# A change to a kernel

A Trainium2 kernel in raw Bass for eight cores. Each change is traced through the code before it is run; then its result is given, and at the end why.

## The inputs

From the reference program:

~~~python
D_MODEL = 1024
BATCH = 16
SEQ = 4096
DEPTH = 1
GRID_W = 64
CTX_LEN = 256
POOL_WIDTH = 512
POOL_WINDOWS = (2, 4, 8, 16)
POOL_GROUPS = len(POOL_WINDOWS)
POOL_GC = POOL_WIDTH // POOL_GROUPS
N_HEADS = 16
N_KV_HEADS = 4
GROUP = N_HEADS // N_KV_HEADS
HEAD_DIM = 64
ATTN_WIDTH = N_HEADS * HEAD_DIM
KV_WIDTH = N_KV_HEADS * HEAD_DIM
WINDOW = 128
Q_BLOCK = 128
ROPE_BASE = 10000.0
ROPE_AXIS_DIM = HEAD_DIM // 2
EPS = 1e-6
NEG_INF = -1e30
SPLITS = (POOL_WIDTH, POOL_WIDTH, ATTN_WIDTH, KV_WIDTH, KV_WIDTH, ATTN_WIDTH, 2 * D_MODEL)
IN_WIDTH = POOL_WIDTH * 2 + ATTN_WIDTH * 2 + KV_WIDTH * 2 + 2 * D_MODEL
K_OFF = 2 * POOL_WIDTH + ATTN_WIDTH
V_OFF = K_OFF + KV_WIDTH
kernel_name = "hybrid_pool_window_gqa_dit_block"
def setup_inputs(seed: int = 0) -> dict:
    key = jax.random.key(seed)
    ks = jax.random.split(key, 16)
    f32 = jnp.float32
    nrm = lambda k, shp, s: jax.random.normal(k, shp, f32) * s
    return {
        "x": nrm(ks[0], (BATCH, SEQ, D_MODEL), 1.0),
        "c": nrm(ks[1], (BATCH, D_MODEL), 1.0),
        "ctx": nrm(ks[2], (BATCH, CTX_LEN, D_MODEL), 1.0),
        "c_ctx": nrm(ks[3], (D_MODEL,), 1.0),
        "w_mod": nrm(ks[4], (DEPTH, D_MODEL, 3 * D_MODEL), 0.5 * D_MODEL ** -0.5),
        "b_mod": nrm(ks[5], (DEPTH, 3 * D_MODEL), 0.02),
        "norm_pre_g": 1.0 + nrm(ks[6], (DEPTH, D_MODEL), 0.05),
        "norm_post_g": 1.0 + nrm(ks[7], (DEPTH, D_MODEL), 0.05),
        "w_in": nrm(ks[8], (DEPTH, D_MODEL, IN_WIDTH), D_MODEL ** -0.5),
        "pool_w": nrm(ks[9], (DEPTH, POOL_GROUPS, POOL_GC, POOL_GC), POOL_GC ** -0.5),
        "pool_scale": 0.5 + nrm(ks[10], (DEPTH, POOL_WIDTH), 0.1),
        "sink": nrm(ks[11], (DEPTH, N_HEADS), 0.5),
        "w_branch_a": nrm(ks[12], (DEPTH, POOL_WIDTH, D_MODEL), POOL_WIDTH ** -0.5),
        "w_branch_b": nrm(ks[13], (DEPTH, ATTN_WIDTH, D_MODEL), ATTN_WIDTH ** -0.5),
        "w_out": nrm(ks[14], (DEPTH, D_MODEL, D_MODEL), D_MODEL ** -0.5),
    }
~~~

## The kernel

This version passes the check below. Parts that the changes do not touch are left out, as marked.

~~~python
import numpy as np
from contextlib import ExitStack
import concourse.bass as bass
import concourse.mybir as mybir
from concourse.ap import AP
from concourse.bass_utils import run_bass_kernel_spmd
F32 = mybir.dt.float32
BF16 = mybir.dt.bfloat16
AF = mybir.ActivationFunctionType
ALU = mybir.AluOpType
D = 1024
NCORES = 8
BPC = 2
CTX = 256
EPS = 1e-6
BIG = 3.0e38
NWB = 11
POOL_WINDOWS = (2, 4, 8, 16)
ENGINES = ("pe", "act", "dve", "pool", "sp")
class Buf:
    __slots__ = ("name", "last_w", "readers", "excl", "touch")
    def __init__(self, name, excl=False):
        self.name = name
        self.last_w = None
        self.readers = []
        self.touch = 0
        self.excl = excl
class Tracker:
    def __init__(self):
        self.ops = {e: [] for e in ENGINES}
        self.count = {}
        self.known = {e: {} for e in ENGINES}
        self.snap = {}
        self.opn = 0
    def _need(self, eng, ev, waits):
        if ev is None:
            return
        key, val = ev
        if eng == "pe" and key == "pe":
            return
        if self.known[eng].get(key, 0) >= val:
            return
        if val > self.count.get(key, 0):
            raise RuntimeError(f"pending event {ev} needed by {eng}")
        waits[key] = max(waits.get(key, 0), val)
    def _apply_waits(self, eng, waits):
        kn = self.known[eng]
        for key, val in waits.items():
            if kn.get(key, 0) < val:
                kn[key] = val
            sn = self.snap.get((key, val))
            if sn:
                for k2, v2 in sn.items():
                    if kn.get(k2, 0) < v2:
                        kn[k2] = v2
    def emit(self, eng, fn, reads=(), writes=(), inc=True, dma_sem=None):
# ... lines 57 to 92 left out
    def barrier(self):
        allv = dict(self.count)
        for eng in ENGINES:
            waits = {}
            for key, val in allv.items():
                if val > 0 and self.known[eng].get(key, 0) < val:
                    if eng == "pe" and key == "pe":
                        continue
                    waits[key] = val
            self._apply_waits(eng, waits)
            if waits:
                self.ops[eng].append((sorted(waits.items()), None, None))
    def final_wait(self, eng, keys):
        waits = {k: self.count[k] for k in keys if self.count.get(k, 0) > 0}
        self._apply_waits(eng, waits)
        self.ops[eng].append((sorted(waits.items()), None, None))
    def replay_engine(self, eng, eobj, sems):
        for waits, fn, incspec in self.ops[eng]:
            for key, val in waits:
                eobj.wait_ge(sems[key], val)
            if fn is None:
                continue
            ins = fn(eobj)
            if incspec is not None:
                ins.then_inc(sems[incspec[0]], incspec[1])
def rope_tables(L):
    nt = L // 128
    t = np.arange(L)
    freqs = (10000.0 ** (-np.arange(16, dtype=np.float64) / 16.0)).astype(np.float32)
    out = np.zeros((128, 2, L), np.float64)
    for a, pos in enumerate((t // 64, t % 64)):
        ang = (freqs[:, None] * pos.astype(np.float32)[None, :]).astype(np.float32).astype(np.float64)
        for g in range(4):
            out[32 * g + 16 * a:32 * g + 16 * a + 16, 0] = np.cos(ang)
            out[32 * g + 16 * a:32 * g + 16 * a + 16, 1] = np.sin(ang)
    return np.ascontiguousarray(out.reshape(128, 2, nt, 128).transpose(2, 0, 1, 3).reshape(nt, 128, 256).astype(np.float32))
def edge_tables():
    out = np.ones((2, 4, 8), np.float64)
    for g, w in enumerate(POOL_WINDOWS):
        h = w // 2
        for c in range(8):
            if c < h:
                out[0, g, c] = w / (c + h)
            back = 8 - c
            if back < h:
                out[1, g, c] = w / (back + h)
    return np.ascontiguousarray(np.broadcast_to(out.reshape(1, 64), (128, 64)).astype(np.float32))
def mask_tables():
    kk = np.arange(128)[:, None]
    qq = np.arange(128)[None, :]
    m = np.zeros((128, 2, 128), np.float32)
    m[:, 0, :] = np.where(qq <= kk, BIG, 0.0)
    m[:, 1, :] = np.where(kk <= qq, BIG, 0.0)
    return m.reshape(128, 256)
def build_program(L, STOP=0):
    NT = L // 128
    nc = bass.Bass("TRN2", target_bir_lowering=False, dynamic_dma_scratch_size=2048)
    def din(name, shape):
        return nc.dram_tensor(name, list(shape), F32, kind="ExternalInput").ap()
    x_d = din("x", [BPC, L, D])
    ctx_d = din("ctx", [BPC, CTX, D])
# ... lines 154 to 170 left out
    y_d = nc.dram_tensor("y", [BPC, L, D], F32, kind="ExternalOutput").ap()
    ggs_d = nc.dram_tensor("gg_scr", [BPC, D], F32, kind="ExternalOutput").ap()
    tr = Tracker()
    E = tr.emit
    es = ExitStack()
    semkeys = list(ENGINES)
    def pstep(t):
        return t[:].ap[0][0]
    def view(t, off, dims):
        a = t[:]
        return AP(a.tensor, a.offset + off, [[a.ap[0][0], 128]] + [list(d) for d in dims])
    def pview(t, p0, pn, off, dims):
        a = t[p0:p0 + pn]
        return AP(a.tensor, a.offset + off, [[a.ap[0][0], pn]] + [list(d) for d in dims])
    with es:
        def view2(t):
            a = t[:].bitcast(BF16)
            return AP(a.tensor, a.offset, [list(a.ap[0]), [1024, 8], [1, 1024]])
        def sb(name, shape, dt, stack=es):
            return stack.enter_context(nc.sbuf_tensor("s_" + name, list(shape), dt))
        W = sb("W", [128, NWB, 8, 512], BF16)
# ... lines 192 to 199 left out
        gs = sb("gs", [128, 32], F32)
        sh = sb("sh", [128, 32], F32)
        gg = sb("gg", [128, D], F32)
        esink = sb("esink", [128, 16], F32)
        NR = 4
        NH = 4
        NS = 4
# ... lines 207 to 212 left out
        hT = [sb(f"hT{i}", [128, 8, 128], BF16) for i in range(NH)]
# ... lines 214 to 218 left out
        XW = NR * 128 + 16
# ... lines 220 to 226 left out
        PT = sb("PT", [128, 5, 4, 512], BF16)
# ... lines 228 to 234 left out
        NPB = 8
        pbank = [es.enter_context(nc.psum_tensor(f"pb{i}", [128, 512], F32)) for i in range(NPB)]
        pbuf = [Buf(f"pb{i}", excl=True) for i in range(NPB)]
        def _lru(bufs):
            i = min(range(len(bufs)), key=lambda j: bufs[j].touch)
            tr.opn += 1
            bufs[i].touch = tr.opn
            return i
        def next_bank():
            i = _lru(pbuf)
            return pbank[i], pbuf[i]
        B = {}
        def bf(name):
            if name not in B:
                B[name] = Buf(name)
            return B[name]
        dma_sems = []
        def dsem(name):
            if name not in dma_sems:
                dma_sems.append(name)
            return name
        E("pool", lambda e: e.memset(mh[:], -0.5), writes=[bf("mh")])
        def ld(dst_ap, src_ap, bname):
            s_ = dsem("d_" + bname)
            E("sp", lambda e: e.dma_start(out=dst_ap, in_=src_ap), writes=[bf(bname)], dma_sem=s_)
        tmp_off = [0]
        def early(n):
            a = tmp_off[0]
            tmp_off[0] += n
            return xr[:, a:a + n]
        sinkb, cT, sc, mT, bmodT, gpreT = [early(n) for n in (16, 32, 32, 64, 24, 8)]
        brow = [ub[0:4, :], pview(sA, 0, 4, 0, [[1, 512]])]
        q1f = qT[1][0:4].bitcast(F32)
# ... lines 268 to 270 left out
        EARLY = [bf(n) for n in ("sinkb", "cT", "sc", "mT", "bmodT", "gpreT", "grow0")]
        def make_ident(t, n, nm):
            E("pool", lambda e: e.memset(t[:], 0.0), writes=[bf(nm)])
            E("pool", lambda e: e.affine_select(out=t[:], in_=t[:], pattern=[[-1, n]], compare_op=ALU.not_equal,
                                                fill=1.0, base=0, channel_multiplier=1),
              reads=[bf(nm)], writes=[bf(nm)])
        make_ident(ident4, 4, "ident4")
        make_ident(ident, 128, "ident")
        def f32_blocks(t, off):
            a = t[:].bitcast(F32)
            return AP(a.tensor, a.offset + off, [list(a.ap[0]), [1, 4096]])
        def f32_at(t, off, k, n):
            a = t[:].bitcast(F32)
            return AP(a.tensor, a.offset + off + k * 512, [list(a.ap[0]), [1, n]])
        wm_home = {0: (wmf[0], None), 1: (wmf[1], None), 2: (W, 7), 3: (W, 9), 4: (wmf[0], None), 5: (wmf[1], None)}
        def wm_bufs(blk):
            return [bf(f"wmf{blk % 2}")] if wm_home[blk][1] is None else [bf(f"W{wm_home[blk][1] + i}") for i in range(2)]
        def wm_rhs(blk, k):
            t, b0 = wm_home[blk]
            return t[:, k, :] if b0 is None else f32_at(t, b0 * 2048, k, 512)
        def load_wmod(blk, q):
            t, b0 = wm_home[blk]
            dst = view(t, 0, [[1, 4096]]) if b0 is None else f32_blocks(t, b0 * 2048)
            E(q, lambda e: e.dma_start(out=dst, in_=wmod_d[blk]), writes=wm_bufs(blk), dma_sem=dsem(f"d_wm{blk}"))
        def load_cast(dst, src, bname, reads=(), also=()):
            E("pool", lambda e: e.dma_start(out=dst, in_=src), reads=reads, writes=[bf(bname)] + list(also), dma_sem=dsem("d_c" + bname))
        def load_w(blk, reads=()):
            load_cast(view(W, blk * 4096, [[1, 4096]]), win_d[blk], f"W{blk}", reads=reads)
        def flat2(t):
            a = t[:].bitcast(BF16)
            return AP(a.tensor, a.offset, [list(a.ap[0]), [1, 8192]])
        def mod_mm(blk):
            pg, pgb = next_bank()
            for k in range(8):
                E("pe", lambda e, k=k: e.matmul(out=pg[0:4, :], lhsT=sc[:, k * 4:(k + 1) * 4], rhs=wm_rhs(blk, k),
                                                start=(k == 0), stop=(k == 7)),
                  reads=wm_bufs(blk) + [bf("sc")], writes=[pgb], inc=(k == 7))
            return pg, pgb
        def mod_row(blk, pg, pgb):
            mr, mrb = scr[blk % 2][0:4, :], bf(f"scr{blk % 2}")
            E("dve", lambda e: e.tensor_copy(out=mr, in_=pg[0:4, :]), reads=[pgb], writes=[mrb])
        def mod_fin(blk):
            mr, mrb = scr[blk % 2][0:4, :], bf(f"scr{blk % 2}")
            psA, psAb = next_bank()
            for cc in range(4):
                ch = blk * 4 + cc
                E("pe", lambda e, cc=cc, ch=ch: e.matmul(out=psA[:, ch * 4:(ch + 1) * 4], lhsT=mr[:, cc * 128:(cc + 1) * 128],
                                                         rhs=ident4[:], start=True, stop=True),
                  reads=[mrb, bf("ident4")], writes=[psAb], inc=(cc == 3))
            E("dve", lambda e: e.tensor_tensor(out=view(mT, blk * 16, [[4, 4], [1, 4]]), in0=view(psA, blk * 16, [[4, 4], [1, 4]]),
                                               in1=view(bmodT, blk * 4, [[1, 4], [0, 4]]), op=ALU.add),
              reads=[psAb, bf("bmodT")], writes=[bf("mT")])
        def gate_block(h):
            pg, pgb = mod_mm(4 + h)
            s, sb_ = next_scr()
            E("dve", lambda e: e.tensor_tensor(out=s[0:4, :], in0=pg[0:4, :], in1=brow[h], op=ALU.add), reads=[pgb, browb[h]], writes=[sb_])
            E("dve", lambda e: e.scalar_tensor_tensor(out=s[0:4, :], in0=s[0:4, :], scalar=32.0, in1=grow[h], op0=ALU.mult, op1=ALU.mult),
              reads=[sb_] + growb[h], writes=[sb_])
            E("sp", lambda e: e.dma_start(out=ggs_d[:, h * 512:(h + 1) * 512], in_=s[0:BPC, :]), reads=[sb_], writes=[bf(f"ggs{h}")],
              dma_sem=dsem(f"d_ggs{h}"))
        ld(cT, cT_d, "cT")
        load_wmod(0, "sp")
        load_wmod(1, "sp")
        ld(bmodT, bmodT_d, "bmodT")
        load_wmod(2, "sp")
        E("act", lambda e: e.activation(out=sc, in_=cT, func=AF.Tanh, scale=0.5), reads=[bf("cT")], writes=[bf("sc")])
        E("dve", lambda e: e.scalar_tensor_tensor(out=sc, in0=sc, scalar=1.0, in1=cT, op0=ALU.add, op1=ALU.mult),
          reads=[bf("sc"), bf("cT")], writes=[bf("sc")])
        E("dve", lambda e: e.tensor_scalar_mul(out=sc, in0=sc, scalar1=0.5), reads=[bf("sc")], writes=[bf("sc")])
        def mod_end():
            E("dve", lambda e: e.tensor_copy(out=sh[:], in_=mT[:, 0:32]), reads=[bf("mT")], writes=[bf("sh")])
            E("dve", lambda e: e.scalar_tensor_tensor(out=view(gs, 0, [[4, 8], [1, 4]]), in0=view(mT, 32, [[4, 8], [1, 4]]), scalar=1.0,
                                                      in1=view(gpreT, 0, [[1, 8], [0, 4]]), op0=ALU.add, op1=ALU.mult),
              reads=[bf("mT"), bf("gpreT")], writes=[bf("gs")])
            E("dve", lambda e: e.tensor_scalar_mul(out=gs[:], in0=gs[:], scalar1=32.0), reads=[bf("gs")], writes=[bf("gs")])
        def weights_a():
            load_w(0, reads=[bf("W7")])
            load_cast(view(PT, 0, [[1, 4096]]), wxa_d, "wxaT")
            load_w(2)
            load_w(3)
        def weights_b():
            load_wmod(4, "pool")
            load_wmod(5, "pool")
            load_w(4)
            load_w(5)
            load_w(6)
            load_cast(view(maskb, 0, [[1, 256]]), mask_d, "maskb")
        def weights_c():
            load_w(7)
            load_cast(view(Wa, 0, [[1, 4096]]), wa_d, "Wa", also=[bf("st2"), bf("st3")])
            load_w(8)
        def weights_d():
            load_cast(flat2(wmf[0]), wb_d, "wmf0")
            load_w(9)
            load_w(10)
            load_cast(flat2(wmf[1]), wout_d, "wmf1")
        def load_gg(b):
            E("sp", lambda e: e.dma_start(out=gg[:], in_=ggs_d[b:b + 1, :].partition_broadcast(128)),
              reads=[bf("ggs0"), bf("ggs1")], writes=[bf("gg")], dma_sem=dsem("d_gg"))
        TT = BPC * NT
        c_eps1 = float(D * EPS)
        c_eps2 = float(D * 16.0 * EPS)
        scr_n = [0]
        def next_scr():
            j = scr_n[0] % NS
            scr_n[0] += 1
            return scr[j], bf(f"scr{j}")
        def make_wp():
            for g in range(4):
                E("dve", lambda e, g=g: e.scalar_tensor_tensor(out=mg[:, g * 128:(g + 1) * 128], in0=scr[3][:, g * 128:(g + 1) * 128],
                                                               scalar=-1.0 / POOL_WINDOWS[g], in1=scr[2][:, g * 128:(g + 1) * 128],
                                                               op0=ALU.mult, op1=ALU.mult),
                  reads=[bf("scr2"), bf("scr3")], writes=[bf("Wp")])
        def fold_pool():
            for k in range(8):
                pb, pbb = next_bank()
                for g in range(4):
                    E("pe", lambda e, k=k, g=g, pb=pb: e.matmul(out=pb[:, g * 128:(g + 1) * 128], lhsT=view(PT, g * 1024 + k * 128, [[1, 128]]),
                                                                rhs=mg[:, g * 128:(g + 1) * 128], start=True, stop=True),
                      reads=[bf("wxaT"), bf("Wp")], writes=[pbb], inc=(g == 3))
                if k % 2 == 0:
                    E("act", lambda e, k=k, pb=pb: e.activation(out=W[:, 1, k, :], in_=pb[:, :], func=AF.Copy), reads=[pbb], writes=[bf("W1")])
                else:
                    E("dve", lambda e, k=k, pb=pb: e.tensor_copy(out=W[:, 1, k, :], in_=pb[:, :]), reads=[pbb], writes=[bf("W1b")])
        for j in range(NR):
# ... lines 396 to 400 left out
        def load_item(kind, j):
            slot = loads_n[0] % 2
            loads_n[0] += 1
            src = ctx_d[j // 2, (j % 2) * 128:(j % 2 + 1) * 128, :] if kind == "ctx" else x_d[j // NT, (j % NT) * 128:(j % NT + 1) * 128, :]
            E("sp", lambda e: e.dma_start(out=xs_[slot][:], in_=src), writes=[bf(f"xt{slot}")], dma_sem=dsem(f"d_x{slot}"))
        def load_rope(t):
            E("sp", lambda e: e.dma_start(out=view(ropet, 0, [[1, 256]]), in_=rope_d[t % NT]), writes=[bf("ropet")], dma_sem=dsem("d_rope"))
        def norm_src():
            slot = norms_n[0] % 2
            return xs_[slot][:], bf(f"xt{slot}")
        def norm_sq(src=None):
            xt, xb = src or norm_src()
            E("act", lambda e: e.activation(out=xsb[:], in_=xt, func=AF.Square, accum_out=small[:, 0:1]),
              reads=[xb], writes=[bf("xsb"), bf("ss")])
        def norm_rs():
            E("dve", lambda e: e.tensor_scalar_add(out=small[:, 1:2], in0=small[:, 0:1], scalar1=c_eps1), reads=[bf("ss")], writes=[bf("ssb")])
            E("pool", lambda e: e.tensor_tensor(out=small[:, 2:3], in0=small[:, 1:2], in1=mh[:], op=ALU.pow),
              reads=[bf("ssb"), bf("mh")], writes=[bf("rstd")])
        def norm_sc(src=None):
            xt, xb = src or norm_src()
            if src is None:
                norms_n[0] += 1
            E("act", lambda e: e.activation(out=xsb[:], in_=xt, func=AF.Copy, scale=small[:, 2:3]),
              reads=[xb, bf("rstd")], writes=[bf("xsb")])
        def norm_front(src=None):
            norm_sq(src)
            norm_rs()
            norm_sc(src)
        STAGE = [(PT, 2048, "st0"), (PT, 3072, "st1"), (Wa, 0, "st2"), (Wa, 1024, "st3")]
        def staged(i):
            t, off, nm = STAGE[i]
            a = t[:].bitcast(F32)
            return AP(a.tensor, a.offset + off, [list(a.ap[0]), [1, D]]), bf(nm)
        def load_staged(i, src, reads=()):
            dst, b_ = staged(i)
            E("sp", lambda e: e.dma_start(out=dst, in_=src), reads=reads, writes=[b_], dma_sem=dsem(f"d_st{i}"))
        def yb_bufs(k):
            return [bf(f"yb{k // 2}_{2 * (k % 2) + r}") for r in range(2)]
        FRONT = 3
        ALL_YB = [b for k in range(8) for b in yb_bufs(k)]
        def turn(dst, src, rd, wr, sem):
            E("sp", lambda e: e.dma_start(out=dst, in_=src, transpose=True), reads=rd, writes=wr, dma_sem=dsem(sem))
        def turn_pe(src, rds, ks=range(8)):
            pb, pbb = next_bank()
            tp = pb[:].bitcast(BF16)
            for k in ks:
                E("pe", lambda e, k=k: e.transpose(out=tp[:, k * 128:(k + 1) * 128], in_=src[:, k * 128:(k + 1) * 128], identity=ident[:]),
                  reads=rds[k] + [bf("ident")], writes=[pbb], inc=(k == ks[-1]))
            return tp, pbb
        def norm_mod(dst, nm, j, src=None, srcb=None, also=False, ks=range(8)):
            for k in ks:
                E("dve", lambda e, k=k: e.tensor_scalar(out=dst[:, k, :], in0=(dst[:, k, :] if src is None else src[:, k * 128:(k + 1) * 128]),
                                                        scalar1=gs[:, k * 4 + j:k * 4 + j + 1], scalar2=sh[:, k * 4 + j:k * 4 + j + 1],
                                                        op0=ALU.mult, op1=ALU.add),
                  reads=[bf(f"{nm}_{k}") if src is None else srcb, bf("gs"), bf("sh")], writes=[bf(f"{nm}_{k}")] + (also(k) if also else []))
        def turn_lat(t):
            if t > FRONT:
                turn(hT[t % NH][:], xsb[:], [bf("xsb")], [bf(f"hT{t % NH}_{k}") for k in range(8)], f"d_thT{t % NH}")
        turned = {}
        def mod_lat(t, ks=range(8)):
            if t > FRONT:
                norm_mod(hT[t % NH], f"hT{t % NH}", t // NT, ks=ks)
            else:
                if t not in turned:
                    turned[t] = turn_pe(xsb, [[bf("xsb")]] * 8)
                norm_mod(hT[t % NH], f"hT{t % NH}", t // NT, *turned[t], ks=ks)
        CT = [(hTc, "hTc"), (ybT[:], "ybTc")]
        def ct_also(j, k=None):
            if j:
                return [bf("ybT")]
            return ALL_YB if k is None else yb_bufs(k)
        def turn_front(dst, names, also=()):
            tp, tpb = turn_pe(xsb, [[bf("xsb")]] * 8)
            flat = AP(dst.tensor, dst.offset, [list(dst.ap[0]), [1, D]])
            E("act", lambda e: e.activation(out=flat, in_=tp, func=AF.Copy), reads=[tpb], writes=[bf(n) for n in names] + list(also))
        def turn_ctx(j):
            h, hn = CT[j]
            turn_front(h, [f"{hn}_{k}" for k in range(8)], ct_also(j))
        def mod_ctx(j):
            h, hn = CT[j]
            norm_mod(h, hn, 2, also=lambda k: ct_also(j, k))
        def tok_cols(pb, pbb, h, hn, wblk, c0, n, last=True, also=()):
            for k in range(8):
                E("pe", lambda e, k=k: e.matmul(out=pb[:, c0:c0 + n], lhsT=h[:, k, :], rhs=W[:, wblk, k, c0:c0 + n],
                                                start=(k == 0), stop=(k == 7)),
                  reads=[bf(f"{hn}_{k}"), bf(f"W{wblk}")] + list(also), writes=[pbb], inc=(k == 7 and last))
        def feat_cols(pb, pbb, h, hn, wblk, nch=4, last=True, also=()):
            for c in range(nch):
                for k in range(8):
                    E("pe", lambda e, c=c, k=k: e.matmul(out=pb[:, c * 128:(c + 1) * 128], lhsT=W[:, wblk, k, c * 128:(c + 1) * 128], rhs=h[:, k, :],
                                                         start=(k == 0), stop=(k == 7)),
                      reads=[bf(f"{hn}_{k}"), bf(f"W{wblk}")] + list(also), writes=[pbb], inc=(k == 7 and c == nch - 1 and last))
        def tok_block(t, wblk):
            pb, pbb = next_bank()
            tok_cols(pb, pbb, hT[t % NH], f"hT{t % NH}", wblk, 0, 512)
            return pb, pbb
        def feat_block(t, wblk, also=()):
            pb, pbb = next_bank()
            feat_cols(pb, pbb, hT[t % NH], f"hT{t % NH}", wblk, also=also)
            return pb, pbb
        def kv_mm(h, hn, also=()):
            pb, pbb = next_bank()
            feat_cols(pb, pbb, h, hn, 0, nch=2, last=False)
            tok_cols(pb, pbb, h, hn, 0, 256, 256, also=also)
            return pb, pbb
        def P_kv(t):
            pb, pbb = kv_mm(hT[t % NH], f"hT{t % NH}")
            r = t % NR
            rp, rpb = ropet, bf("ropet")
            E("act", lambda e: e.activation(out=Vr[r][:, :, 0:64], in_=view(pb, 256, [[64, 4], [1, 64]]), func=AF.Copy),
              reads=[pbb], writes=[bf(f"Vr{r}")])
            s, sb_ = next_scr()
            E("dve", lambda e: e.tensor_tensor(out=view(s, 0, [[128, 2], [1, 128]]), in0=view(pb, 0, [[128, 2], [1, 128]]),
                                               in1=view(rp, 0, [[0, 2], [1, 128]]), op=ALU.mult), reads=[pbb, rpb], writes=[sb_])
            E("dve", lambda e: e.tensor_tensor(out=view(s, 256, [[128, 2], [1, 128]]), in0=view(pb, 128, [[-128, 2], [1, 128]]),
                                               in1=view(rp, 128, [[0, 2], [1, 128]]), op=ALU.mult), reads=[pbb, rpb], writes=[sb_])
            for x in range(2):
                E("pool", lambda e, x=x: e.tensor_tensor(out=kT[r][:, x, :], in0=s[:, x * 128:(x + 1) * 128], in1=s[:, 256 + x * 128:384 + x * 128],
                                                         op=(ALU.subtract if x == 0 else ALU.add)), reads=[sb_], writes=[bf(f"kT{r}")])
        def ctx_kv(b, j):
            h, hn = CT[j]
            pb, pbb = kv_mm(h, hn, also=ct_also(j))
            E("act", lambda e: e.activation(out=vc[b % 2][:, j, :, 0:64], in_=view(pb, 256, [[64, 4], [1, 64]]), func=AF.Copy),
              reads=[pbb], writes=[bf(f"vc{b % 2}_{j}")])
            E("act", lambda e: e.activation(out=kTc[b % 2][:, :, j * 128:(j + 1) * 128], in_=view(pb, 0, [[128, 2], [1, 128]]), func=AF.Copy),
              reads=[pbb], writes=[bf(f"kTc{b % 2}_{j}")])
        def xpv(off, g0, ng, n):
            return view(xp, g0 * XW + off, [[XW, ng], [1, n]])
        def P_xa(t):
            pb, pbb = feat_block(t, 1, also=[bf("W1b")])
            r = t % NR
            E("act", lambda e: e.activation(out=xpv(8 + r * 128, 0, 4, 128), in_=view(pb, 0, [[128, 4], [1, 128]]), func=AF.Copy),
              reads=[pbb], writes=[bf(f"xp{r}")])
            if r == NR - 1 and (t + 1) % NT:
                E("pool", lambda e: e.tensor_copy(out=xpv(0, 0, 4, 8), in_=xpv(NR * 128, 0, 4, 8)), reads=[bf(f"xp{r}")], writes=[bf("xpl")])
            if r == 0:
                if t % NT:
                    E("pool", lambda e: e.tensor_copy(out=xpv(8 + NR * 128, 0, 4, 8), in_=xpv(8, 0, 4, 8)), reads=[bf("xp0")], writes=[bf("xpr")])
                else:
                    E("pool", lambda e: e.memset(xpv(0, 0, 4, 8), 0.0), writes=[bf("xpl")])
        def P_q(t):
            q = qT[t % 2]
            rp, rpb = ropet, bf("ropet")
            def mul(pbx, pbxb, cs):
                s, sb_ = next_scr()
                E("dve", lambda e: e.tensor_tensor(out=view(s, 0, [[128, 4], [1, 128]]), in0=view(pbx, 0, [[128, 4], [1, 128]]),
                                                   in1=view(rp, cs * 128, [[0, 4], [1, 128]]), op=ALU.mult), reads=[pbxb, rpb], writes=[sb_])
                return s, sb_
            def comb(x, a, b_, op):
                E("pool", lambda e: e.tensor_tensor(out=view(q, x * 512, [[1, 512]]), in0=a[0][:], in1=b_[0][:], op=op),
                  reads=[a[1], b_[1]], writes=[bf(f"qT{t % 2}_{x}")])
            p1, p1b = feat_block(t, 2)
            a = mul(p1, p1b, 0)
            d = mul(p1, p1b, 1)
            yield
            p2, p2b = feat_block(t, 3)
            c = mul(p2, p2b, 1)
            comb(0, a, c, ALU.subtract)
            e_ = mul(p2, p2b, 0)
            comb(1, d, e_, ALU.add)
            yield
        def gb(t, nb):
            pb, pbb = tok_block(t, 4 + nb)
            E("act", lambda e: e.activation(out=ttmp[:], in_=pb[:, :], func=AF.Tanh, scale=0.5), reads=[pbb], writes=[bf("ttmp")])
            E("dve", lambda e: e.scalar_tensor_tensor(out=Gb[:, nb * 512:(nb + 1) * 512], in0=ttmp[:], scalar=1.0, in1=pb[:, :],
                                                      op0=ALU.add, op1=ALU.mult),
              reads=[bf("ttmp"), pbb], writes=[bf(f"Gb{nb}")])
        def ga(t):
            pb, pbb = feat_block(t, 6)
            E("act", lambda e: e.activation(out=ttmp[:], in_=pb[:, :], func=AF.Tanh, scale=0.5), reads=[pbb], writes=[bf("ttmp")])
            E("dve", lambda e: e.scalar_tensor_tensor(out=Ga[:], in0=ttmp[:], scalar=1.0, in1=pb[:, :], op0=ALU.add, op1=ALU.mult),
              reads=[bf("ttmp"), pbb], writes=[bf("Ga")])
        def pool1(t):
            i, r = t % NT, t % NR
            o = 8 + r * 128
            if i == NT - 1:
                E("pool", lambda e: e.memset(xpv(8 + NR * 128, 0, 4, 8), 0.0), writes=[bf("xpr")])
            rd = [bf("xpl") if r == 0 else bf(f"xp{r - 1}"), bf(f"xp{r}"), bf("xpr") if r == NR - 1 else bf(f"xp{r + 1}")]
            a, b_ = bf("sA"), bf("sB")
            def av(g0, ng, off, n):
                return view(sA, g0 * 142 + off, [[142, ng], [1, n]])
            def bv(g0, ng, off, n):
                return view(sB, (g0 - 1) * 140 + off, [[140, ng], [1, n]])
            def add(out, x, y, reads, writes):
                E("pool", lambda e: e.tensor_tensor(out=out, in0=x, in1=y, op=ALU.add), reads=reads, writes=writes)
            add(av(0, 4, 0, 142), xpv(o - 8, 0, 4, 142), xpv(o - 7, 0, 4, 142), rd, [a])
            add(bv(1, 3, 0, 140), av(1, 3, 0, 140), av(1, 3, 2, 140), [a], [b_])
            add(av(2, 2, 0, 136), bv(2, 2, 0, 136), bv(2, 2, 4, 136), [b_], [a])
            add(bv(3, 1, 0, 128), av(3, 1, 0, 128), av(3, 1, 8, 128), [a], [b_])
            res = [(av(0, 1, 7, 128), a), (bv(1, 1, 6, 128), b_), (av(2, 1, 4, 128), a), (bv(3, 1, 0, 128), b_)]
            if i == 0 or i == NT - 1:
                sd = 0 if i == 0 else 1
                c0 = 0 if i == 0 else 120
                offs = [av(0, 1, 7 + c0, 8), bv(1, 1, 6 + c0, 8), av(2, 1, 4 + c0, 8), bv(3, 1, c0, 8)]
# ... lines 595 to 598 left out
        def pool2(t, res):
            r = t % NR
            for g in range(4):
                E("dve", lambda e, g=g: e.scalar_tensor_tensor(out=view(ya, g * 128, [[128, 1], [1, 128]]), in0=xpv(8 + r * 128, g, 1, 128),
                                                               scalar=float(POOL_WINDOWS[g]), in1=res[g][0], op0=ALU.mult, op1=ALU.subtract),
                  reads=[bf(f"xp{r}"), res[g][1]], writes=[bf(f"ya{g}")] + ([bf("ya")] if g == 0 else []))
            E("dve", lambda e: e.tensor_tensor(out=ya[:], in0=ya[:], in1=Ga[:], op=ALU.mult),
              reads=[bf(f"ya{g}") for g in range(4)] + [bf("Ga")], writes=[bf("ya")] + [bf(f"ya{g}") for g in range(4)])
        def blocks_of(t):
            i = t % NT
            out = []
            if i > 0:
                out.append(("lat", (t - 1) % NR, 0))
            out.append(("lat", t % NR, None))
            if i < NT - 1:
                out.append(("lat", (t + 1) % NR, 1))
            out += [("ctx", 0, None), ("ctx", 1, None)]
            return out
# ... lines 617 to 633 left out
        def mask(t, jb):
            mk = blocks_of(t)[jb][2]
            if mk is None:
                return
            for hh in range(2):
                v = view(PT, (jb * 4 + 2 * hh) * 512, [[128, 8], [1, 128]])
                bs = [bf(f"PT{jb}_{2 * hh}"), bf(f"PT{jb}_{2 * hh + 1}")]
                E("dve", lambda e, v=v: e.tensor_tensor(out=v, in0=v, in1=view(maskb, mk * 128, [[0, 8], [1, 128]]), op=ALU.min),
                  reads=bs + [bf("maskb")], writes=bs)
        def pv(t, g):
# ... lines 644 to 659 left out
            for r in range(4):
                co = (4 * g + r) * 64
                E("dve", lambda e, r=r, co=co: e.scalar_tensor_tensor(out=yb[:, co:co + 64], in0=ob[:, r * 128:r * 128 + 64],
                                                                     scalar=small[:, rc + r:rc + r + 1], in1=Gb[:, co:co + 64],
                                                                     op0=ALU.mult, op1=ALU.mult),
                  reads=[obb, bf(f"rec{g}"), bf(f"Gb{g // 2}")], writes=[bf(f"yb{g}_{r}")])
        def do_ybT(t):
            if t >= FRONT:
                turn(ybT[:], yb[:], ALL_YB, [bf("ybT")], "d_tyb")
            else:
                tp, tpb = turn_pe(yb, [yb_bufs(c) for c in range(8)])
                E("dve", lambda e: e.tensor_copy(out=view(ybT, 0, [[1, 1024]]), in_=tp), reads=[tpb], writes=[bf("ybT")])
        tm_n = [0]
        def gm(t, wblk):
            j = tm_n[0] % 2
            tm_n[0] += 1
            pb, pbb = tok_block(t, wblk)
            E("act", lambda e: e.activation(out=Tm[j][:], in_=pb[:, :], func=AF.Tanh, scale=0.5), reads=[pbb], writes=[bf(f"Tm{j}")])
            return Tm[j], bf(f"Tm{j}")
        def gate_mul(tm, pb, pbb, s, sb_):
            E("dve", lambda e: e.scalar_tensor_tensor(out=s[:], in0=tm[0][:], scalar=1.0, in1=pb[:, :], op0=ALU.add, op1=ALU.mult),
              reads=[tm[1], pbb], writes=[sb_])
            return s, sb_
        def A_mm(tm, rd):
            pa, pab = next_bank()
            for k in range(4):
                E("pe", lambda e, k=k: e.matmul(out=pa[:, :], lhsT=ya[:, k * 128:(k + 1) * 128], rhs=Wa[:, k, rd * 512:(rd + 1) * 512],
                                                start=(k == 0), stop=(k == 3)),
                  reads=[bf("ya"), bf("Wa")], writes=[pab], inc=(k == 3))
            return gate_mul(tm, pa, pab, ub, bf("ub"))
        def B_mm(tm, rd, u):
            pbk, pbkb = next_bank()
            for k in range(8):
                E("pe", lambda e, k=k: e.matmul(out=pbk[:, :], lhsT=ybT[:, k, :], rhs=Wb[:, k, rd * 512:(rd + 1) * 512],
                                                start=(k == 0), stop=(k == 7)),
                  reads=[bf("ybT"), bf("wmf0")], writes=[pbkb], inc=(k == 7))
            v = gate_mul(tm, pbk, pbkb, *next_scr())
            E("pool", lambda e: e.tensor_tensor(out=mg[:, rd * 512:(rd + 1) * 512], in0=u[0][:], in1=v[0][:], op=ALU.add),
              reads=[u[1], v[1]], writes=[bf(f"mg{rd}")] + ([bf("Wp")] if rd == 0 else []))
        def do_mgT(t):
            if t >= FRONT - 1:
                turn(mgT[:], mg[:], [bf("mg0"), bf("mg1")], [bf("mgT")], "d_tmg")
            else:
                tp, tpb = turn_pe(mg, [[bf(f"mg{c // 4}")] for c in range(8)])
                E("act", lambda e: e.activation(out=view(mgT, 0, [[1, 1024]]), in_=tp, func=AF.Copy), reads=[tpb], writes=[bf("mgT")])
        def turn_mg_half(h):
            tp, tpb = turn_pe(mg, [[bf(f"mg{c // 4}")] for c in range(8)], ks=range(4 * h, 4 * h + 4))
            E("act", lambda e: e.activation(out=view(hT[TT % NH], h * 512, [[1, 512]]), in_=tp[:, h * 512:(h + 1) * 512], func=AF.Copy),
              reads=[tpb], writes=[bf(f"hT{TT % NH}_{k}") for k in range(4 * h, 4 * h + 4)])
        def last_evac(t, so):
            slot = (norms_n[0] - 1) % 2
            xt, xb = xs_[slot], bf(f"xt{slot}")
            for nb in range(2):
                s, sb_ = so[nb]
                E("dve", lambda e, nb=nb, s=s: e.scalar_tensor_tensor(out=xt[:, nb * 512:(nb + 1) * 512], in0=s[:], scalar=small[:, 6:7],
                                                                    in1=xt[:, nb * 512:(nb + 1) * 512], op0=ALU.mult, op1=ALU.add),
                  reads=[sb_, bf("r2"), xb], writes=[bf(f"xl{nb}")])
                E("sp", lambda e, nb=nb: e.dma_start(out=y_d[t // NT, (t % NT) * 128:(t % NT + 1) * 128, nb * 512:(nb + 1) * 512],
                                                     in_=xt[:, nb * 512:(nb + 1) * 512]),
                  reads=[bf(f"xl{nb}")], writes=[bf(f"xl{nb}")], dma_sem=dsem(f"d_yl{nb}"))
        def finish():
            t = TT - 1
# ... lines 722 to 734 left out
            turn_mg_half(1)
            so = [out_mm(t, nb, hT[TT % NH], f"hT{TT % NH}") for nb in range(2)]
            out_stat(t)
            last_evac(t, so)
        def load_res(t):
            E("sp", lambda e: e.dma_start(out=xr[:], in_=x_d[t // NT, (t % NT) * 128:(t % NT + 1) * 128, :]), writes=[bf("xr0"), bf("xr1")] + (EARLY if t == 0 else []),
              dma_sem=dsem("d_xr"))
        def out_mm(t, nb, src=mgT, nm=None):
            pb, pbb = next_bank()
            for k in range(8):
                E("pe", lambda e, k=k: e.matmul(out=pb[:, :], lhsT=src[:, k, :], rhs=Wo[:, k, nb * 512:(nb + 1) * 512],
                                                start=(k == 0), stop=(k == 7)),
                  reads=[bf(f"{nm}_{k}") if nm else bf("mgT"), bf("wmf1")], writes=[pbb], inc=(k == 7))
            E("act", lambda e: e.activation(out=ttmp[:], in_=pb[:, :], func=AF.Square, accum_out=small[:, 3 + nb:4 + nb]),
              reads=[pbb], writes=[bf("ttmp"), bf(f"ss2_{nb}")])
            s, sb_ = next_scr()
            E("dve", lambda e: e.tensor_tensor(out=s[:], in0=pb[:, :], in1=gg[:, nb * 512:(nb + 1) * 512], op=ALU.mult),
              reads=[pbb, bf("gg")], writes=[sb_])
            return s, sb_
        def out_stat(t):
            E("dve", lambda e: e.scalar_tensor_tensor(out=small[:, 5:6], in0=small[:, 3:4], scalar=c_eps2, in1=small[:, 4:5], op0=ALU.add, op1=ALU.add),
              reads=[bf("ss2_0"), bf("ss2_1")], writes=[bf("ss2s")])
            E("pool", lambda e: e.tensor_tensor(out=small[:, 6:7], in0=small[:, 5:6], in1=mh[:], op=ALU.pow),
              reads=[bf("ss2s"), bf("mh")], writes=[bf("r2")])
        def out_evac(t, so):
            for nb in range(2):
                s, sb_ = so[nb]
                E("dve", lambda e, nb=nb, s=s: e.scalar_tensor_tensor(out=xr[:, nb * 512:(nb + 1) * 512], in0=s[:], scalar=small[:, 6:7],
                                                                    in1=xr[:, nb * 512:(nb + 1) * 512], op0=ALU.mult, op1=ALU.add),
                  reads=[sb_, bf("r2"), bf(f"xr{nb}")], writes=[bf(f"xr{nb}")])
            E("sp", lambda e: e.dma_start(out=y_d[t // NT, (t % NT) * 128:(t % NT + 1) * 128, :], in_=xr[:]), reads=[bf("xr0"), bf("xr1")], writes=[bf("xr0"), bf("xr1")],
              dma_sem=dsem("d_y"))
        seq = [("ctx", 0), ("ctx", 1)] + [("lat", t) for t in range(2, TT)]
        seq_n = [0]
        def next_load():
            if seq_n[0] < len(seq):
                load_item(*seq[seq_n[0]])
                seq_n[0] += 1
        def start_loads():
            next_load()
            next_load()
        def period(p):
            hasA, hasG, hasP, hasO = 0 <= p < TT, 0 <= p - 1 < TT, 0 <= p + 1 < TT, 0 <= p - 2 < TT
            nxt = p >= 0 and p + 2 < TT
            nb = len(blocks_of(p)) if hasA else 0
            visits = iter(range(nb))
            pend = []
            def vis():
                for m in pend:
                    mask(p, m)
                pend.clear()
                jb = next(visits, None)
                if jb is not None:
                    visit(p, jb)
                    pend.append(jb)
            if p == 1:
                load_gg(0)
            if hasO:
                load_res(p - 2)
            vis()
            if hasP:
                P_kv(p + 1)
            if hasG:
                tm = gm(p - 1, 7)
            vis()
            if hasG:
                u = A_mm(tm, 0)
            if hasO:
                so = [out_mm(p - 2, nb_) for nb_ in range(2)]
                out_stat(p - 2)
                if (p - 1) % NT == 0 and p - 1 < TT:
                    load_gg((p - 1) // NT)
            vis()
            if hasP:
                P_xa(p + 1)
            if hasG:
# ... lines 811 to 814 left out
            if nxt:
                norm_sq()
            q = P_q(p + 1) if hasP else iter(())
            next(q, None)
            if nxt:
                norm_rs()
            next(q, None)
            if p + 2 < TT:
                load_rope(p + 2)
            vis()
            if nxt:
                norm_sc()
                next_load()
                turn_lat(p + 2)
            if hasG:
                B_mm(tm, 0, u)
            if hasG:
                tm = gm(p - 1, 9)
            vis()
            if hasG:
                u = A_mm(tm, 1)
            if hasA:
                res = pool1(p)
                pv(p, 0)
                pv(p, 1)
            if hasG:
                tm = gm(p - 1, 10)
            if hasA:
                pv(p, 2)
                pv(p, 3)
            if hasG:
                B_mm(tm, 1, u)
            if nxt:
                mod_lat(p + 2, range(4))
            if hasA:
                ga(p)
                do_ybT(p)
            if hasP:
                gb(p + 1, 0)
            if nxt:
                mod_lat(p + 2, range(4, 8))
            if hasG:
                do_mgT(p - 1)
            if hasP:
                gb(p + 1, 1)
            if hasA:
                pool2(p, res)
        start_loads()
        load_wmod(3, "sp")
        ld(gpreT, gpreT_d, "gpreT")
        for i in range(2):
            load_staged(i, x_d[0, i * 128:(i + 1) * 128, :])
        ld(scr[2][:], pscale_d.partition_broadcast(128), "scr2")
        ld(scr[3][:], poolw_d, "scr3")
        load_rope(0)
        ld(sinkb, sink_d.partition_broadcast(128), "sinkb")
        ld(view(edge, 0, [[1, 64]]), edge_d, "edge")
        for h in range(2):
            for dst, b_, src, nm in ((brow[h], [browb[h]], bgate_d, "br"), (grow[h], growb[h], gpost_d, "gr")):
                E("sp", lambda e, dst=dst, src=src, h=h: e.dma_start(out=dst, in_=src[:, h * 512:(h + 1) * 512].partition_broadcast(4)),
                  writes=b_, dma_sem=dsem(f"d_{nm}{h}"))
        g0 = mod_mm(0)
        mod_row(0, *g0)
        weights_a()
        for j in range(2):
            load_staged(2 + j, ctx_d[1, j * 128:(j + 1) * 128, :], reads=[bf("W0")] if j == 0 else [])
        norm_front()
        g1 = mod_mm(1)
        mod_fin(0)
        turn_ctx(0)
        mod_row(1, *g1)
        norm_front()
        g2 = mod_mm(2)
        mod_fin(1)
        turn_ctx(1)
        mod_row(2, *g2)
        norm_front(staged(0))
        g3 = mod_mm(3)
        mod_fin(2)
        turn_front(hT[0][:], [f"hT0_{k}" for k in range(8)])
        mod_row(3, *g3)
        norm_front(staged(1))
        weights_b()
        mod_fin(3)
        mod_end()
        E("act", lambda e: e.activation(out=esink[:], in_=sinkb, func=AF.Exp), reads=[bf("sinkb")], writes=[bf("esink")])
        make_wp()
        mod_ctx(0)
        ctx_kv(0, 0)
        mod_ctx(1)
        ctx_kv(0, 1)
        turn_front(hT[1][:], [f"hT1_{k}" for k in range(8)])
        norm_mod(hT[0], "hT0", 0)
        fold_pool()
        P_kv(0)
        norm_front(staged(2))
        P_xa(0)
        turn_ctx(0)
        mod_ctx(0)
        norm_front(staged(3))
        q = P_q(0)
        next(q)
        ctx_kv(1, 0)
        turn_ctx(1)
        mod_ctx(1)
        next(q)
        ctx_kv(1, 1)
        norm_mod(hT[1], "hT1", 0)
        next_load()
        next_load()
        load_rope(1)
        weights_c()
        gate_block(0)
        gate_block(1)
        weights_d()
        gb(0, 0)
        gb(0, 1)
        for p in range(0, TT):
            period(p)
        finish()
        tr.final_wait("sp", [k for k in dma_sems if k.startswith("d_y")])
        print("sbuf remaining", nc.sbuf_bytes_remaining, {e: len(tr.ops[e]) for e in ENGINES})
        sems = {}
        for k in list(ENGINES) + dma_sems:
            sems[k] = es.enter_context(nc.semaphore(k))
        with nc.Block() as block:
            @block.sync
            def _(e):
                tr.replay_engine("sp", e, sems)
            @block.scalar
            def _(e):
                tr.replay_engine("act", e, sems)
            @block.vector
            def _(e):
                tr.replay_engine("dve", e, sems)
            @block.gpsimd
            def _(e):
                tr.replay_engine("pool", e, sems)
            @block.tensor
            def _(e):
                tr.replay_engine("pe", e, sems)
    return nc
# ... lines 957 to 959 left out
    def split_halves(a, nr):
        a = a.reshape(D, 4, nr, 2, 2, 16)
        return a.transpose(0, 4, 2, 1, 3, 5).reshape(D, -1)
# ... lines 963 to 972 left out
    def blocks(a):
        n = a.shape[1] // 512
        return f(a.reshape(8, 128, n, 512).transpose(2, 1, 0, 3).reshape(n, 128, 4096))
    def rows(a):
        return f(a.reshape(-1, 128, a.shape[1]).transpose(1, 0, 2).reshape(128, -1))
# ... lines 978 to 997 left out
_PROGRAMS = {}
# ... lines 999 to 1004 left out
    Bn, L, _ = x.shape
# ... lines 1006 to 1026 left out
def kernel(**inputs):
    return kernel_impl(**inputs)
~~~

## The check

Each version is built for the chip and then run in the instruction-level simulator with its race detector on. The run must end, and the outputs must be finite and agree with the reference within bounds. A version can fail by a data race, a semaphore race, a deadlock, NaN or inf, wrong values, a read of memory that it has not written, or a refusal by the build. The simulator fills memory that was never written with NaN and refuses most reads of bytes that still belong to an earlier tile. The race detector takes semaphore waits and drains, with what follows from them, as order. Queue order serves between TensorE's matmuls and transposes, except in the row-tile case below; on another engine it does not order a compute instruction's write after an earlier compute instruction's read, whatever the distance. It also counts as data races, when nothing orders them, two engines on one PSUM bank and 32-partition quadrant, reads included; two matmuls from different row tiles of one tiling mode into one bank and quadrant; and two Pool instructions in which different Q7 cores both read or both write the same 16 partitions, the cores being counted from each operand's start partition. A wait on an engine's compute instruction covers its earlier compute instructions. Most reads of SBUF or PSUM bytes last written under another tensor's name are refused, padding included.

## Change 1, to the kernel above

~~~diff
--- before.py
+++ after.py
@@ -337,14 +337,16 @@
         E("dve", lambda e: e.scalar_tensor_tensor(out=sc, in0=sc, scalar=1.0, in1=cT, op0=ALU.add, op1=ALU.mult),
           reads=[bf("sc"), bf("cT")], writes=[bf("sc")])
         E("dve", lambda e: e.tensor_scalar_mul(out=sc, in0=sc, scalar1=0.5), reads=[bf("sc")], writes=[bf("sc")])
-        def mod_end():
-            E("dve", lambda e: e.tensor_copy(out=sh[:], in_=mT[:, 0:32]), reads=[bf("mT")], writes=[bf("sh")])
-            E("dve", lambda e: e.scalar_tensor_tensor(out=view(gs, 0, [[4, 8], [1, 4]]), in0=view(mT, 32, [[4, 8], [1, 4]]), scalar=1.0,
-                                                      in1=view(gpreT, 0, [[1, 8], [0, 4]]), op0=ALU.add, op1=ALU.mult),
-              reads=[bf("mT"), bf("gpreT")], writes=[bf("gs")])
-            E("dve", lambda e: e.tensor_scalar_mul(out=gs[:], in0=gs[:], scalar1=32.0), reads=[bf("gs")], writes=[bf("gs")])
+        def mod_end(h):
+            if h == 0:
+                E("dve", lambda e: e.tensor_copy(out=sh[:], in_=mT[:, 0:32]), reads=[bf("mT")], writes=[bf("sh")])
+            E("dve", lambda e: e.scalar_tensor_tensor(out=view(gs, h * 16, [[4, 4], [1, 4]]), in0=view(mT, 32 + h * 16, [[4, 4], [1, 4]]), scalar=1.0,
+                                                      in1=view(gpreT, h * 4, [[1, 4], [0, 4]]), op0=ALU.add, op1=ALU.mult),
+              reads=[bf("mT"), bf("gpreT")], writes=[bf(f"gs{h}")])
+            E("dve", lambda e: e.tensor_scalar_mul(out=gs[:, h * 16:h * 16 + 16], in0=gs[:, h * 16:h * 16 + 16], scalar1=32.0),
+              reads=[bf(f"gs{h}")], writes=[bf(f"gs{h}")])
         def weights_a():
-            load_w(0, reads=[bf("W7")])
+            load_w(0, reads=[bf("W9")])
             load_cast(view(PT, 0, [[1, 4096]]), wxa_d, "wxaT")
             load_w(2)
             load_w(3)
@@ -452,7 +454,7 @@
                 E("dve", lambda e, k=k: e.tensor_scalar(out=dst[:, k, :], in0=(dst[:, k, :] if src is None else src[:, k * 128:(k + 1) * 128]),
                                                         scalar1=gs[:, k * 4 + j:k * 4 + j + 1], scalar2=sh[:, k * 4 + j:k * 4 + j + 1],
                                                         op0=ALU.mult, op1=ALU.add),
-                  reads=[bf(f"{nm}_{k}") if src is None else srcb, bf("gs"), bf("sh")], writes=[bf(f"{nm}_{k}")] + (also(k) if also else []))
+                  reads=[bf(f"{nm}_{k}") if src is None else srcb, bf(f"gs{k // 4}"), bf("sh")], writes=[bf(f"{nm}_{k}")] + (also(k) if also else []))
         def turn_lat(t):
             if t > FRONT:
                 turn(hT[t % NH][:], xsb[:], [bf("xsb")], [bf(f"hT{t % NH}_{k}") for k in range(8)], f"d_thT{t % NH}")
@@ -476,9 +478,9 @@
         def turn_ctx(j):
             h, hn = CT[j]
             turn_front(h, [f"{hn}_{k}" for k in range(8)], ct_also(j))
-        def mod_ctx(j):
+        def mod_ctx(j, ks=range(8)):
             h, hn = CT[j]
-            norm_mod(h, hn, 2, also=lambda k: ct_also(j, k))
+            norm_mod(h, hn, 2, also=(lambda k: []) if j else (lambda k: ct_also(j, k)), ks=ks)
         def tok_cols(pb, pbb, h, hn, wblk, c0, n, last=True, also=()):
             for k in range(8):
                 E("pe", lambda e, k=k: e.matmul(out=pb[:, c0:c0 + n], lhsT=h[:, k, :], rhs=W[:, wblk, k, c0:c0 + n],
@@ -777,7 +779,7 @@
             hasA, hasG, hasP, hasO = 0 <= p < TT, 0 <= p - 1 < TT, 0 <= p + 1 < TT, 0 <= p - 2 < TT
             nxt = p >= 0 and p + 2 < TT
             nb = len(blocks_of(p)) if hasA else 0
-            visits = iter(range(nb))
+            visits = iter([0, 2, 1, 3] if p == 0 and nb == 4 else range(nb))
             pend = []
             def vis():
                 for m in pend:
@@ -848,9 +850,12 @@
                 mod_lat(p + 2, range(4))
             if hasA:
                 ga(p)
+            if hasA and p:
                 do_ybT(p)
             if hasP:
                 gb(p + 1, 0)
+            if p == 0:
+                do_ybT(p)
             if nxt:
                 mod_lat(p + 2, range(4, 8))
             if hasG:
@@ -859,71 +864,84 @@
                 gb(p + 1, 1)
             if hasA:
                 pool2(p, res)
+        LO, HI = range(4), range(4, 8)
+        H0 = [f"hT0_{k}" for k in range(8)]
+        H1 = [f"hT1_{k}" for k in range(8)]
         start_loads()
+        load_staged(0, x_d[0, 0:128, :])
         load_wmod(3, "sp")
         ld(gpreT, gpreT_d, "gpreT")
-        for i in range(2):
-            load_staged(i, x_d[0, i * 128:(i + 1) * 128, :])
         ld(scr[2][:], pscale_d.partition_broadcast(128), "scr2")
         ld(scr[3][:], poolw_d, "scr3")
         load_rope(0)
+        load_staged(1, x_d[0, 128:256, :])
         ld(sinkb, sink_d.partition_broadcast(128), "sinkb")
         ld(view(edge, 0, [[1, 64]]), edge_d, "edge")
+        g0 = mod_mm(0)
+        mod_row(0, *g0)
+        norm_front()
+        weights_a()
+        for j in range(2):
+            load_staged(2 + j, ctx_d[1, j * 128:(j + 1) * 128, :], reads=[bf("W0")] if j == 0 else [])
         for h in range(2):
             for dst, b_, src, nm in ((brow[h], [browb[h]], bgate_d, "br"), (grow[h], growb[h], gpost_d, "gr")):
                 E("sp", lambda e, dst=dst, src=src, h=h: e.dma_start(out=dst, in_=src[:, h * 512:(h + 1) * 512].partition_broadcast(4)),
                   writes=b_, dma_sem=dsem(f"d_{nm}{h}"))
-        g0 = mod_mm(0)
-        mod_row(0, *g0)
-        weights_a()
-        for j in range(2):
-            load_staged(2 + j, ctx_d[1, j * 128:(j + 1) * 128, :], reads=[bf("W0")] if j == 0 else [])
-        norm_front()
         g1 = mod_mm(1)
         mod_fin(0)
         turn_ctx(0)
         mod_row(1, *g1)
         norm_front()
+        next_load()
+        next_load()
         g2 = mod_mm(2)
         mod_fin(1)
         turn_ctx(1)
         mod_row(2, *g2)
-        norm_front(staged(0))
+        norm_sq(staged(0))
         g3 = mod_mm(3)
         mod_fin(2)
-        turn_front(hT[0][:], [f"hT0_{k}" for k in range(8)])
+        mod_end(0)
+        norm_rs()
+        norm_sc(staged(0))
+        mod_ctx(0, LO)
+        mod_ctx(1, LO)
+        make_wp()
+        turn_front(hT[0][:], H0)
         mod_row(3, *g3)
-        norm_front(staged(1))
+        mod_fin(3)
+        mod_end(1)
+        mod_ctx(0, HI)
+        mod_ctx(1, HI)
         weights_b()
-        mod_fin(3)
-        mod_end()
-        E("act", lambda e: e.activation(out=esink[:], in_=sinkb, func=AF.Exp), reads=[bf("sinkb")], writes=[bf("esink")])
-        make_wp()
-        mod_ctx(0)
         ctx_kv(0, 0)
-        mod_ctx(1)
         ctx_kv(0, 1)
-        turn_front(hT[1][:], [f"hT1_{k}" for k in range(8)])
+        norm_sq(staged(1))
         norm_mod(hT[0], "hT0", 0)
+        norm_rs()
+        norm_sc(staged(1))
+        P_kv(0)
         fold_pool()
-        P_kv(0)
-        norm_front(staged(2))
+        turn_front(hT[1][:], H1)
+        norm_sq(staged(2))
         P_xa(0)
+        norm_rs()
+        norm_sc(staged(2))
         turn_ctx(0)
-        mod_ctx(0)
-        norm_front(staged(3))
+        norm_sq(staged(3))
         q = P_q(0)
         next(q)
+        mod_ctx(0)
+        norm_rs()
+        norm_sc(staged(3))
+        turn_ctx(1)
         ctx_kv(1, 0)
-        turn_ctx(1)
         mod_ctx(1)
+        weights_c()
         next(q)
         ctx_kv(1, 1)
         norm_mod(hT[1], "hT1", 0)
-        next_load()
-        next_load()
         load_rope(1)
-        weights_c()
         gate_block(0)
         gate_block(1)
         weights_d()
~~~

### Trace

1. The hunks, in order.
- `mod_end(h)`: `gs` is written in two halves named `gs0` and `gs1`; `sh` is written only at h == 0.
- `weights_a`: the W0 load is paced by `W9`, not `W7`.
- `norm_mod`: reads `gs{k // 4}`.
- `mod_ctx`: gains `ks`; for j = 1 its `also` list becomes empty.
- `visits`: order 0, 2, 1, 3 in period 0.
- `do_ybT(0)`: moves behind `gb(1, 0)`.
- Preamble: loads, `norm_*`, `mod_ctx`, `make_wp`, `fold_pool`, `weights_b`, `weights_c` and `next_load` are reordered. One ACT line on `esink` stands among the minus lines.

2. Are the `gs` halves filled from written `mT` columns? `mod_fin(blk)` writes `mT` columns blk*16 to blk*16+15. `mod_end(0)` follows `mod_fin(2)`: `sh` takes columns 0..31 (blocks 0, 1), and `gs` 0..15 takes `mT` 32..47 (block 2). `mod_end(1)` follows `mod_fin(3)` and takes 48..63 with `gpreT` 4..7. In `norm_mod`, k = 0 and 3 read `gs` columns 0..15 (`gs0`), k = 4 and 7 read 16..31 (`gs1`). `mod_ctx(0, LO)` and `mod_ctx(1, LO)` follow `mod_end(0)`; every HI or full call follows `mod_end(1)`. The only remaining `gs` names are `gs0` and `gs1`, so no reader is left on the old name.

3. Can `reads=[bf("W9")]` hang? The SP queue issues `load_wmod(3, "sp")`, which writes `W9` and `W10`, before `load_staged(2, ..., reads=[bf("W0")])`. The DMA that Pool waits for on `W9` is therefore issued before SP waits for `W0`. The br and gr loads stand behind that wait, and W0 does not depend on them. No cycle. `load_w(9)` in `weights_d` writes `W9` after `mod_mm(3)` read it under `wm_bufs(3)`.

4. Does `mod_ctx(1)` without `ybT` lose an order? `turn_ctx(1)` writes `ybTc_0..7` and `ybT`. `norm_mod` reads and writes each `ybTc_k`. `kv_mm` reads each `ybTc_k` in both parts, and `ybT` in the token part. The second `turn_ctx(1)` writes both names, so PE's reads of the first are named. `do_ybT(0)` writes `ybT`, whose readers include PE's `ctx_kv(1, 1)` matmuls, and those wait on the DVE writes of every `ybTc_k`. The DVE write is thus ordered through PE. For j = 0 the `yb_bufs(k)` list stays.

5. Does the split norm overwrite `xsb` too soon? The ACT order is `norm_sq(staged(0))`, `norm_sc(staged(0))`, `turn_front(hT[0])`, then `norm_sq(staged(1))`, `norm_sc`, `turn_front(hT[1])`, then staged 2 with `turn_ctx(0)`, then staged 3 with `turn_ctx(1)`. Each new square comes after the transposes that read the former `xsb`, and each pair shares the name `xsb`. `small[:, 0:3]` goes through `ss`, `ssb`, `rstd` once per item. Every transposed item is the intended one.

6. Slots: `loads_n` gives ctx 0 slot 0 and ctx 1 slot 1. The two moved `next_load` calls follow both `norm_front()` calls, so latents 2 and 3 go to slots 0 and 1 behind reads of `xt0` and `xt1`. `norms_n` is 2 at period 0, which is slot 0, latent 2. The staged calls pass a source and leave the counter alone.

7. `make_wp` reads `scr[2]` and `scr[3]`, loaded on SP. `mod_row` touches only scratch 0 and 1. `P_kv(0)` draws scratch 0 and `P_q(0)` draws 1, 2, 3, 0, all after `make_wp`. `fold_pool` still precedes `P_xa(0)`, the first reader of `W1`. `norm_mod(hT[0])` precedes `P_kv(0)`.

8. Staging space: st0 is PT bytes 8192..12287, st1 is 12288..16383, and wxaT is 0..8191, disjoint. `weights_c` overwrites `Wa` with `also=[bf("st2"), bf("st3")]`, and now stands after `norm_sc(staged(3))`. It fills W7 and W8 after `mod_mm(2)`.

9. PSUM: g3 holds a bank while `mod_fin(2)` and `turn_front(hT[0])` take one each before `mod_row(3)`. With eight least-recently-touched banks, g3's bank is not chosen. Between the two `next(q)` steps nothing keeps an unread bank.

10. Visit order at p = 0: blocks are lat 0, lat 1 (mask 1), ctx 0, ctx 1, so nb = 4. The second `vis()` now takes ctx block 2, the third takes block 1 after `P_kv(1)`, and the next one emits its mask. Five printed `vis()` calls precede `pv(0, 0)`, so all four blocks and the mask are out. `visit` is left out; its alias handling cannot be traced. `gb(1, 0)` writes `Gb0` after all four `pv` calls of period 0, whether `do_ybT(0)` is before or after it.

11. Who writes `esink` after the change? The minus line is `E("act", lambda e: e.activation(out=esink[:], in_=sinkb, func=AF.Exp), reads=[bf("sinkb")], writes=[bf("esink")])`. The plus lines of that hunk run from `LO, HI = range(4), range(4, 8)` to `weights_c()`, and none names `esink`. No other hunk does either, and the hunk offsets (337 to 337, 452 to 454, 848 to 850, 859 to 864) agree with the printed hunks, so nothing is hidden between them. `ld(sinkb, ...)` still loads the raw sinks into `xr`, but nothing moves them on.

12. Is `esink` read? It is a tensor of its own, `sb("esink", [128, 16], F32)`, 16 columns for 16 heads. The softmax denominator is formed in the unprinted front of `pv`, before the printed `scalar=small[:, rc + r:rc + r + 1]` with `rec{g}`. The reader's line is left out. The kernel must fold the sink in to match the reference, and `esink` is the only printed on-chip product of `sinkb`. The first `pv(0, 0)` would then read bytes that no instruction writes. The tracker raises only on pending events, so a name with no writer gives no wait and no error at build. The fault appears at the read in period 0.

13. Weighing. Steps 2 to 10 leave no unordered pair and no cycle. The lost `esink` write does not depend on the schedule. Two outcomes could describe it: a read of never-written memory, and NaN from the simulator's fill. The read comes first, in period 0's `pv`, so the forecast is a failure by a read of unwritten memory, with NaN as the near alternative name.

Verdict before the run: it reads memory that it has not written, or goes out of bounds (chance of passing: 4 in 100).

### Result

The version read memory that it had not written, or went out of bounds.

~~~text
RuntimeError: Attempt to read data for sbuf tensor s_esink (id: 18) accessed memory that's uninitialized
~~~

## Trying a fix

Steps 11 and 12 found this fault: `s_esink` in the message is the tensor of `sb("esink", [128, 16], F32)`, whose Exp line the preamble hunk dropped. The id 18 is only its tensor number. The Exp write must return before `period(0)`, after the `sinkb` load.

~~~diff
--- before.py
+++ after.py
@@ -912,4 +912,5 @@
         mod_fin(3)
         mod_end(1)
+        E("act", lambda e: e.activation(out=esink[:], in_=sinkb, func=AF.Exp), reads=[bf("sinkb")], writes=[bf("esink")])
         mod_ctx(0, HI)
         mod_ctx(1, HI)
~~~

The Exp fills all 16 columns before any `pv`, and its read waits for the `sinkb` load. That load stands on SP ahead of the waits for `W0`, so no cycle appears. The `xr` bytes stay live until `load_res(0)`, which names `sinkb` through `EARLY`. No space is added. The remaining risk is a fault hidden behind the first one: the unprinted `visit` under the order 0, 2, 1, 3 and its aliases with the staging areas. Chance of passing: 88 in 100.

The patched version passed the check.

The run confirms that the missing `esink` write was the fault and that no second one hid behind it; the patched version was not run on a chip. The patch cures the fault and gives up no printed part of the change. The write strictly has to precede only the first read of `esink`, whose line is left out; placing it before `period(0)` is a safe bound, since the forecast puts that read in period 0. The forecast's doubt about `visit` guessed at left-out lines.

## Why change 1 failed

The deciding rule is the check's: most reads of memory that the version has not written are refused. The printed part of `Tracker` raises only for a pending event, so a buffer name without a writer stopped nothing while the program was built. Before the change, the Exp line after `mod_end()` protected the later reads.

A chip would be harmed too (not run): by the code, `esink` would hold whatever bytes were already there instead of the exponentials of the sinks, so any result formed from it would be wrong.

The trace in hindsight. Step 11 decided it: it looked for the removed `esink` line among the plus lines, found it nowhere, and used the hunk offsets to rule out hidden text between the hunks.

Step 12 rested on left-out lines: it placed the reader in the unprinted front of `pv`. The message settles that `esink` is read while unwritten, but not which instruction reads it. Step 10 left `visit` untraced, and step 9 leaned on the bank choice, which goes by `touch`, a field that the unprinted part of `emit` may also set.

The patched version adds one line to the failing one and passed the check, so in the simulator the doubts over the `W9` pacing, the empty `also` list, the bank held for `g3` and the visit order 0, 2, 1, 3 are settled for these lines together. No run tested any of them alone.

To carry over. When a change rewrites a long setup sequence, match each removed instruction with an added one by its output buffer; for any left over, check whether that buffer still has a writer before its first read, since a tracker that follows names may raise nothing for a name without one.
